# A change to a kernel

A Trainium2 kernel in raw Bass. Each change is traced through the code before it is run; then its result is given, and at the end why.

## The inputs

From the reference program:

~~~python
D_MODEL = 1024
BATCH = 1
SEQ = 512
DEPTH = 2
HEAD_DIM = 64
GROUP_HEADS = 4
GROUP_WIDTH = GROUP_HEADS * HEAD_DIM
N_GROUPS = 4
MIX_WIDTH = N_GROUPS * GROUP_WIDTH
BLOCK = 128
NEG_INF = -1e30
FOX_H = GROUP_HEADS
FOX_BIAS_INIT = 3.0
MLA_H = GROUP_HEADS
MLA_Q_RANK = D_MODEL // 4
MLA_KV_RANK = D_MODEL // 8
MLA_NOPE = HEAD_DIM
MLA_ROPE = HEAD_DIM // 2
MLA_V = HEAD_DIM
ROPE_THETA = 10000.0
SB_H = GROUP_HEADS
SWA_H = GROUP_HEADS
SWA_KV_H = 2
WINDOW = 128
D_FF = ((8 * D_MODEL + 767) // 768) * 256
ALPHA = (2.0 * DEPTH) ** 0.25
BETA = (8.0 * DEPTH) ** -0.25
SPLIT_SIZES = (
    FOX_H * HEAD_DIM, FOX_H * HEAD_DIM, FOX_H * HEAD_DIM, FOX_H,
    MLA_Q_RANK, MLA_KV_RANK, MLA_ROPE,
    SB_H * HEAD_DIM, SB_H * HEAD_DIM, SB_H * HEAD_DIM,
    SWA_H * HEAD_DIM, SWA_KV_H * HEAD_DIM, SWA_KV_H * HEAD_DIM,
)
IN_WIDTH = sum(SPLIT_SIZES)
MIX_WIDTH_2 = D_MODEL
DA_WIDTH = MIX_WIDTH_2 // 2
SC_WIDTH = MIX_WIDTH_2 // 4
DA_HEAD_DIM = 64
Q_BLOCK = 128
def setup_inputs(seed=0):
    out = dict(first_inputs(seed))
    for name, value in second_inputs(seed + 1).items():
        if name != "x":
            out[name + "_2"] = value
    return out
def setup_inputs(seed=0):
    import zlib
    import numpy as np
    out = dict(_drawn_inputs(seed))
    spreads = {}
    factors = {'fox_b_f': 26.392,
     'mla_g_q': 8.0,
     'mla_g_kv': 4.183,
     'swa_sinks': 3.68,
     'mix_g': 2.832,
     'ffn1_norm_2': 4.28,
     'lam_k1_2': 5.857,
     'lam_k2_2': 8.0,
     'subln_gain_2': 20.45,
     'lru_conv_b_2': 13.626,
     'lru_ba_2': 170.939,
     'lru_bx_2': 64.0,
     'ffn2_norm_2': 6.345,
     'final_norm_2': 21.102,
     'mix_norm_2': 3.077,
     'lru_wa_2': 3.109}
    for name, (base, spread) in spreads.items():
        noise = np.random.default_rng([zlib.crc32(name.encode()), seed]).standard_normal(out[name].shape)
        drawn = base * np.exp(spread * noise) if base else spread * noise
        out[name] = __import__('jax').numpy.asarray(drawn.astype(out[name].dtype))
    for name, factor in factors.items():
        out[name] = (out[name] * factor).astype(out[name].dtype)
    return out
~~~

## The kernel

This version passes the check below. Parts that the changes do not touch are left out, as marked.

~~~python
from contextlib import ExitStack, contextmanager
import math
import numpy as np
import concourse.bass as bass
from concourse import mybir
F32 = mybir.dt.float32
F32R = mybir.dt.float32r
ALU = mybir.AluOpType
ACT = mybir.ActivationFunctionType
AX = mybir.AxisListType
P = 128
D = 1024
S = 512
DEPTH = 2
HD = 64
DC = D // P
# ... lines 17 to 23 left out
SLOTS = 4
UNIT = 8 * P
# ... lines 26 to 84 left out
    for key, begin, end in DIFF_FILLERS:
# ... lines 86 to 90 left out
    return next((key for key, _, end in DIFF_FILLERS if end == n), None)
# ... lines 92 to 103 left out
    for key, begin, end in FILLERS:
# ... lines 105 to 109 left out
    return next((key for key, _, end in FILLERS if end == n), None)
# ... lines 111 to 113 left out
def t5_parts(bank):
    out = []
    for m in range(8):
        lo, hi = max(m * T5W, bank * S), min((m + 1) * T5W, (bank + 1) * S)
        if lo < hi:
            out.append((m, lo - bank * S, slice(lo - m * T5W, hi - m * T5W)))
# ... lines 120 to 146 left out
class Signal:
    def __init__(self, counts, sem, name, credit=0):
        self.counts, self.sem, self.name, self.credit = counts, sem, name, credit
# ... lines 150 to 157 left out
        for key in mine:
# ... lines 159 to 166 left out
        if self.here(key) in known:
            return self.here(key)
        return key if key in known else next(k for k in ((layer, DEPTH - 1, key) for layer in LAYERS) if k in known)
    def done(self, key, n=1):
        key = self.here(key)
        assert key not in self.events, (self.name, key)
        self.total += n
        self.events[key] = [self.total, {}]
        self.open[-1].append(key)
        self.counts.found[self.name] = self.events
        return self.sem, n
    def number(self, key, rounds=None):
        known = self.counts.known
        return self.count(self.find(key), rounds) if known else 1
# ... lines 181 to 186 left out
    def after(self, key, rounds=None):
        return self.sem, self.number(key, rounds)
    def before(self, key):
        return self.sem, self.number(key) - self.credit
    def carried(self, first, again):
        if not self.counts.known:
            return self.sem, 1
        layer, l = self.counts.lap
        return self.sem, self.count((layer, l - 1, again)) if l else self.number(first)
    def slot(self, key, depth):
        if not self.counts.known:
            return 0
        value, loops = self.counts.known[self.name][self.find(key)]
        assert all(each % depth == 0 for each, _ in loops.values()), (self.name, key, loops)
        return (value - self.credit - 1) % depth
def build(nc, t, known):
    counts = Counts(known)
    loop = counts.loop
    with ExitStack() as ctx:
# ... lines 206 to 211 left out
        def signal(name, credit=0):
            s = Signal(counts, ctx.enter_context(nc.semaphore(name)), name, credit)
            counts.signals.append(s)
            return s
        resid = sb("resid", [P, DC, S])
        raw = sb("raw", [P, SLOTS, UNIT])
        w_hi = sb("w_hi", [P, SLOTS, UNIT], F32R)
        w_lo = sb("w_lo", [P, SLOTS, UNIT], F32R)
# ... lines 220 to 240 left out
        xn_hi, xn_lo = overlay(("xn_hi", [P, DC, S], F32R), ("xn_lo", [P, DC, S], F32R))
        sb("place_of_xn", [P, 2 * DC * S])
        h_hi, h_lo = overlay(("h_hi", [P, FC, S], F32R), ("h_lo", [P, FC, S], F32R))
        (qmix, fox_k, fox_v, sb_k, sw_v, swa_k, mla_q, mla_k, mla_v, alibi, cq, rope,
         lat_hi, lat_lo) = overlay(
            ("qmix", [P, DC, S], F32), ("fox_k", [P, 2, S], F32), ("fox_v", [P, TT, 256], F32),
            ("sb_k", [P, 2, S], F32), ("sw_v", [P, TT, 384], F32), ("swa_k", [P, S], F32),
            ("mla_q", [P, 4, S], F32), ("mla_k", [P, 4, S], F32), ("mla_v", [P, TT, 256], F32),
            ("alibi", [P, 4, 256], F32R), ("cq", [P, 3, S], F32), ("rope", [P, 4, S], F32),
            ("lat_hi", [P, 3, S], F32R), ("lat_lo", [P, 3, S], F32R))
        _, probs, probs_t = overlay(("kept_through_attention", [P, 30, S], F32), ("probs", [P, 8, S], F32),
                                    ("probs_t", [P, 2, turned_at(TT), P], F32))
        group_squares = fox_k
        mix2, mix_hi, mix_lo_place, probs2, probs2_t, t5_hi, gate_i = overlay(
            ("mix2", [P, DC, S], F32), ("mix_hi", [P, DC, S], F32R), ("mix_lo", [P, DC, S], F32R),
            ("probs2", [P, 8, S], F32), ("probs2_t", [P, 2, turned_at(TT), P], F32), ("t5_hi", [P, 8, 256], F32R),
            ("gate_i", [P, 2, S], F32))
        _, da_k, mix_hi_late, da_v, _, sc_c, factor_squared, lru_x, lru_g, xr, gate_r, _, _, mix_lo_heads = overlay(
            ("mix2_again", [P, DC, S], F32), ("da_k", [P, 4, S], F32), ("mix_hi_late", [P, 4, S], F32),
            ("da_v", [P, TT, S], F32), ("mix_lo_late", [P, 4, S], F32), ("sc_c", [P, 2, S], F32),
            ("factor_squared", [P, 2, S], F32), ("lru_x", [P, 2, S], F32), ("lru_g", [P, 2, S], F32), ("xr", [P, 2, S], F32),
            ("gate_r", [P, 2, S], F32), ("gap", [P, S], F32), ("t5_hi_again", [P, 8, 256], F32),
            ("mix_lo_heads", [P, 3, S], F32R))
        sc_x = mix_hi_late[:, 0:2, :]
        lru_a, lru_w = work[:, 0:2, :], work[:, 2, :].rearrange("p (m k) -> p m k", k=P)
        def mix_lo_of(c):
            return mix_lo_heads[:, c, :] if c < 3 else mix_lo_place[:, c, :]
        bucket_of, rel, rel_far, rel_rows, rel_hi, rel_lo, bucket_r, _, t5_row = overlay(
            ("bucket_of", [P, T5W], F32), ("rel", [P, 8], F32), ("rel_far", [P, 8], F32),
            ("rel_rows", [P, 8, P], F32), ("rel_hi", [P, 8, P], F32R), ("rel_lo", [P, 8, P], F32R),
            ("bucket_r", [P, T5W], F32R), ("kept_for_queries", [P, 2288], F32), ("t5_row", [P, 8, T5W], F32))
        sb("place_of_h", [P, 2 * FC * S])
        bank_a = [ctx.enter_context(nc.psum_tensor(f"bank_a{i}", [P, S], F32)) for i in range(2)]
        bank_v = [ctx.enter_context(nc.psum_tensor(f"bank_v{i}", [P, S], F32)) for i in range(2)]
        bank_s = [ctx.enter_context(nc.psum_tensor(f"bank_s{i}", [P, S], F32)) for i in range(4)]
        stat_bank = bank_s[3]
        out_in_scores = bank_s[1]
        def first_place(c, s):
            return ln_square[:, c % 2, HALVES[(c // 2) % 2 if s else 0]]
        def factor_banks(s):
            return bank_s[1 + s], bank_s[0 if s else 3]
        running_sum, running_squares = bank_s[2], bank_s[3]
        def latent_rows_bank(n):
            return bank_s[2 + n]
        def final_column(tile):
            return (bank_s[3], bank_s[3], bank_s[1], bank_s[2])[tile][:, tile % 2:tile % 2 + 1]
        def final_factor(s):
            return bank_s[3 if s else 0][:, HALVES[0]]
        def mix_row_bank(g):
            return bank_s[0] if g == 2 else bank_s[3]
        t5_dram = t["t5_rows"]
        def as_r(ap):
            return ap.bitcast(F32R)
        raw_in = [signal(f"raw_in{u}") for u in range(SLOTS)]
        const_in = signal("const_in")
        rel_in = signal("rel_in")
        x_in = [signal(f"x_in{c}") for c in range(DC)]
        par_in = signal("par_in")
        par2_in = signal("par2_in")
        lru_in = signal("lru_in")
        t5_out = signal("t5_out")
        out_done = signal("out_done")
        fills = signal("fills")
        hi_split = signal("hi_split")
# ... lines 305 to 310 stand in the diff
        a_read = signal("a_read", 2)
        s_read = signal("s_read", 4)
        x_hi = signal("x_hi")
        squared = signal("squared")
        rooted = signal("rooted")
        affine = signal("affine")
        gated = signal("gated")
        act_step = signal("act_step")
        first_hi = signal("first_hi")
        v_read = signal("v_read", 2)
        end_read = signal("end_read")
        x_lo = signal("x_lo")
        value = signal("value")
        centered = signal("centered")
        scaled = signal("scaled")
        factor_ready = signal("factor_ready")
        row_max = signal("row_max")
        probs_ready = signal("probs_ready")
        added = signal("added")
        product = signal("product")
        dve_step = signal("dve_step")
        def last_read(key):
            return act_step.after((*key, "read")) if key in BEFORE_SINKS else s_read.after(key)
        def row_bank(h):
            return bank_s[s_read.slot(("diff", 3, TT - 1, h % 2), 4)]
        def early_end_bank(c):
            return bank_s[s_read.slot(("diff", 3, TT - 2, c), 4)]
        def end_kept(c):
            return (end_read if c < 2 else v_read).after(("wout", c))
        block = ctx.enter_context(nc.Block())
        @block.sync
        def _(sp):
            for kind, n in HEAD:
                if kind == "x" and n >= X_ON_ACT:
                    sp.dma_start(resid[:, n, :], t["x"][n]).then_inc(*x_in[n].done("x", 16))
                elif kind == "w":
                    sp.dma_start(raw[:, n, :], t["w_stream"][0, n]).then_inc(*raw_in[n].done("head", 16))
            for name, dest in (("rel", rel[0:BUCKETS, :]), ("rel_far", rel_far[0:BUCKETS, :]),
                               ("bucket_of", bucket_of[0:BUCKETS + 1, :])):
                sp.dma_start(dest, t[name]).then_inc(*rel_in.done(name, 16))
            for name, dest in (("ident", ident[:, :]), ("mask", work[:, 0, 0:P]), ("strict", work[:, 0, P:2 * P])):
                sp.dma_start(dest, t[name]).then_inc(*const_in.done(name, 16))
            with loop(sp, "stream", UNITS // SLOTS - 1) as i:
                for u in range(SLOTS):
                    sp.wait_ge(*w_split.before(("unit", u)))
                    sp.dma_start(raw[:, u, :], t["w_stream"][i + 1, u]
                                 ).then_inc(*raw_in[u].done("unit", 16))
            for s, cut in enumerate(HALVES):
                for c in range(0, DC, 2):
                    sp.wait_ge(*scaled.after(("final", c + 1, s)))
                    sp.dma_start(t["out"][:, c:c + 2, cut], resid[:, c:c + 2, cut]).then_inc(*out_done.done(("out", c, s), 16))
            sp.wait_ge(*out_done.after(("out", DC - 2, 1)))
        @block.gpsimd
# ... lines 364 to 369 stand in the diff
            pool.wait_ge(*fills.after("ones"))
            with loop(pool, "stream", UNITS // SLOTS - 1):
                for u in range(SLOTS):
                    pool.wait_ge(*raw_in[u].after("unit"))
                    for n, (left, cut) in enumerate(((half_used, slice(0, UNIT // 2)), (w_used, slice(UNIT // 2, UNIT)))):
                        pool.wait_ge(left.sem, w_split.before(("unit", u))[1])
# ... lines 376 to 383 stand in the diff
                pe.wait_ge(*a_read.before(key))
                return bank_a[a_read.slot(key, 2)]
            def v_bank(key):
                pe.wait_ge(*v_read.before(key))
                return bank_v[v_read.slot(key, 2)]
            def s_banks(keys):
                pe.wait_ge(*s_read.before(keys[-1]))
                return [bank_s[s_read.slot(key, 4)] for key in keys]
# ... lines 392 to 397 stand in the diff
                return pe.matmul(out, lhs_lo, rhs_hi, start=False, stop=last)
# ... lines 399 to 407 stand in the diff
                        inside[c]()
                    mm = mm3(b[:, :], *w_tile(u, c), hi[:, c, :], lo[:, c, :], c == 0, c == DC - 1)
                    if c == DC // 2 - 1:
                        mm.then_inc(*half_used.done(key))
                mm.then_inc(*w_used.done(key))
            def is_split(tag):
                return lambda c: x_lo.after((tag, c))
            def project_rows(tag, n_units, cols):
                per = DC // n_units
                banks = []
                for n in range(n_units):
                    u = unit((tag, "unit", n))
                    for tile in range(TT):
                        if n == 0:
                            banks.append((v_bank if tile % 2 else a_bank)((tag, tile)))
                        cut = slice(tile * P, (tile + 1) * P)
                        for k in range(per):
                            c = n * per + k
                            mm = mm3(banks[tile][:, 0:cols], xn_hi[:, c, cut], xn_lo[:, c, cut],
                                     *w_tile(u, k, cols), c == 0, c == DC - 1)
                            if tile == TT - 1 and k == per // 2 - 1:
                                mm.then_inc(*half_used.done((tag, "unit", n)))
                        if n == n_units - 1 and tile < TT - 1:
                            mm.then_inc(*sums.done((tag, tile)))
                    mm.then_inc(*w_used.done((tag, "unit", n)))
            def token_sums(key, source, n=0, bank=stat_bank):
                for tile in range(TT):
                    mm = pe.matmul(bank[:, n + tile:n + tile + 1], source[:, tile * P:(tile + 1) * P],
                                   ones[:, 0:1], start=True, stop=True, skip_group_check=True)
                mm.then_inc(*sums.done(key))
            def to_rows(out, column, tiles=TT):
                for t in range(tiles):
                    ins = pe.transpose(out[:, t * P:(t + 1) * P], small[:, column + t:column + t + 1].to_broadcast([P, P]),
                                       ident[:, :])
                return ins
            def spread(tag, groups=1):
                pe.wait_ge(*factor_ready.after(tag))
                for g in range(groups):
                    to_rows(bank_s[g], g * TT).then_inc(*sums.done((tag, "spread", g)))
            def square_sums(tag, wait=None, source=work[:, 2, :]):
                pe.wait_ge(*(wait or added.after((tag, DC - 1))))
                token_sums((tag, "sum"), source)
            def early_sums(tag, ready, source):
                pe.wait_ge(*ready)
                token_sums((tag, "sum"), source, 0, a_bank(tag))
            def ln_shift_sum(tag):
                pe.wait_ge(*added.after((tag, "first")))
                pe.matmul(bank_s[0][:, :], shift_weights[:, :], shift_source[:, :], start=True, stop=True
                          ).then_inc(*sums.done((tag, "shift")))
            def ln_stats(tag, s):
                late = range(LN_HALVED[tag], DC) if s else ()
                last = LN_HALVED[tag] - 1 if s else DC - 1
                of_sums = [(ln_sum, added.after(ln_key(tag, last, s, tag, "sum")))]
                of_squares = [(ln_squares, added.after(ln_key(tag, last, s, tag, "squares")))]
                for c in late:
                    of_sums.append((resid[:, c, :], v_read.after(ln_key(tag, c, s))))
                    of_squares.append((ln_square[:, c % 2, :], squared.after(ln_key(tag, c, s, tag))))
                for n, sources in enumerate((of_sums, of_squares)):
                    for _, ready in sources:
                        pe.wait_ge(*ready)
                    for t in range(2):
                        column = bank_s[0][:, 4 * s + 2 * n + t:4 * s + 2 * n + t + 1]
                        tile = slice((2 * s + t) * P, (2 * s + t + 1) * P)
                        for k, (source, _) in enumerate(sources):
                            mm = pe.matmul(column, source[:, tile], ones[:, 0:1], start=k == 0, stop=k == len(sources) - 1,
                                           skip_group_check=True)
                mm.then_inc(*sums.done((tag, "stats", s)))
            def ln_spread(tag, s):
                for n, name in enumerate(("rstd", "offset")):
                    pe.wait_ge(*factor_ready.after((tag, name, s)))
                    to_rows(factor_banks(s)[n][:, HALVES[1]], 16 * s + 10 + 2 * n, 2).then_inc(*sums.done((tag, name, s)))
            def out_chunks(bank, c, ks):
                u = w_used.slot(("wo", c), SLOTS)
                for k in ks:
                    if c == 0 or k < OUTS_IN_STREAM:
                        pe.wait_ge(*x_lo.after(("mixnorm", k)))
                    mm = mm3(bank[:, :], *w_tile(u, k), xn_hi[:, k, :], xn_lo[:, k, :], k == 0, k == DC - 1)
                    if k == DC // 2 - 1:
                        mm.then_inc(*half_used.done(("wo", c)))
                return mm
            def project_out(tag):
                banks = [v_bank(("wo", 0)), None, out_in_scores]
                def chunks(c, ks):
                    return out_chunks(banks[c], c, ks)
                unit(("wo", 0))
                chunks(0, range(0, 4))
                early_sums("swa", added.after(("swa", "squares")), group_squares[:, 0, :])
                unit(("wo", 1))
                banks[1] = v_bank(("wo", 1))
                chunks(1, range(0, 4))
                chunks(0, range(4, 6))
                chunks(1, range(4, 6))
                mix_row(3)
                chunks(2, range(OUTS_IN_STREAM, 6))
                for c in range(OPEN_OUTS):
                    chunks(c, range(6, 8)).then_inc(*w_used.done(("wo", c)))
                for c in range(OPEN_OUTS, DC - 2):
                    u = unit(("wo", c))
                    b = v_bank(("wo", c))
                    for k in range(DC):
                        if c == OPEN_OUTS and k == 4:
                            ln_shift_sum(tag)
                        mm = mm3(b[:, :], *w_tile(u, k), xn_hi[:, k, :], xn_lo[:, k, :], k == 0, k == DC - 1)
                        if k == DC // 2 - 1:
                            mm.then_inc(*half_used.done(("wo", c)))
                    mm.then_inc(*w_used.done(("wo", c)))
                used = [unit(("wo", c)) for c in (DC - 2, DC - 1)]
                for s, cut in enumerate(HALVES):
                    for c, u in zip((DC - 2, DC - 1), used):
                        b = v_bank(("wo", c, s))
                        for k in range(DC):
                            if s == 1 and c == DC - 2 and k == 4:
                                ln_stats(tag, 0)
                            if s == 1 and c == DC - 1 and k == 0:
                                ln_spread(tag, 0)
                            mm = mm3(b[:, cut], *w_tile(u, k), xn_hi[:, k, cut], xn_lo[:, k, cut], k == 0, k == DC - 1)
                            if s == 1 and k == DC // 2 - 1:
                                mm.then_inc(*half_used.done(("wo", c)))
                        mm.then_inc(*(w_used.done(("wo", c)) if s else sums.done(("wo", c, s))))
            FIRST_HIDDEN = ((("gate0", 0), a_bank), (("up0", 0), v_bank), (("gate0", 1), a_bank), (("up0", 1), v_bank))
            def project_halves(tag, keys, wait, stats, spread_factors):
                units, banks = {}, {}
                def chunk(n, c, s):
                    key, bank = keys[n]
# ... lines 532 to 538 stand in the diff
                        mm.then_inc(*half_used.done(key))
                    if s == 1 and c == DC - 1:
                        mm.then_inc(*w_used.done(key))
                for piece in LN_STARTS[tag]:
                    if piece == "stats":
                        stats()
                    elif piece == "factors":
                        spread_factors()
                    else:
                        chunk(*piece, 0)
                for at in range(DC + LN_LAG):
                    for first, c in ((0, at), (2, at - LN_LAG)):
                        if 0 <= c < DC:
                            chunk(first, c, 1)
                            chunk(first + 1, c, 1)
            def project_first(keys):
                units, banks = {}, {}
                for n in range(DC + (len(keys) - 1) * HEAD_LAG):
                    for p, (key, bank) in enumerate(keys):
                        c = n - p * HEAD_LAG
                        if not 0 <= c < DC:
                            continue
                        if p == 0:
                            pe.wait_ge(*x_lo.after(("in1", c)))
                        if c == 0:
                            units[key], banks[key] = unit(key), bank(key)
                        mm = mm3(banks[key][:, :], *w_tile(units[key], c), xn_hi[:, c, :], xn_lo[:, c, :], c == 0, c == DC - 1)
                        if c == DC // 2 - 1:
                            mm.then_inc(*half_used.done(key))
                        if c == DC - 1:
                            mm.then_inc(*w_used.done(key))
            def final_sums(s, opened, closed):
                for tile in (2, 3, 0, 1):
                    column, rows = final_column(tile), slice(tile * P, (tile + 1) * P)
                    if tile // 2 in opened:
                        pe.matmul(column, work[:, 2, rows], ones[:, 0:1], start=True, stop=False, skip_group_check=True)
                    if tile // 2 in closed:
                        mm = pe.matmul(column, work[:, (DC - 1) % 2, rows], ones[:, 0:1], start=False, stop=True,
                                       skip_group_check=True)
                mm.then_inc(*sums.done(("final", "sum", s)))
            def final_spread(s):
                pe.wait_ge(*factor_ready.after(("final", s)))
                to_rows(final_factor(s), 32 + 2 * s, 2).then_inc(*sums.done(("final", "spread", s)))
            def down(tag, norm=None, done=1):
                for c in range(DC):
                    halves = HALVES if norm and c == DC - 1 else (slice(0, S),)
                    for s, cut in enumerate(halves):
                        key = (tag, "down", c, s) if len(halves) > 1 else (tag, "down", c)
                        b = v_bank(key)
# ... lines 588 to 593 stand in the diff
                                pe.wait_ge(*x_lo.after((tag, f"h{f // 2}", f % 2)))
                            elif c == 0:
                                pe.wait_ge(*x_lo.after((tag, "h", f % 2), f // 2 - done))
                            mm = mm3(b[:, cut], *w_tile(u, i % 8), h_hi[:, f, cut], h_lo[:, f, cut], f == 0, f == FC - 1)
                            if s == len(halves) - 1 and (i % 8 == 3 and f < FC - 1 or i % 8 == 4 and f == 0):
                                mm.then_inc(*half_used.done((tag, "wd", i // 8)))
                            if i % 8 == 7 and s == len(halves) - 1:
                                mm.then_inc(*w_used.done((tag, "wd", i // 8)))
                            elif f == FC - 1:
                                mm.then_inc(*sums.done(key))
                            if s == 1 and f == 4 and norm != "final":
                                ln_stats(norm, 0)
                            if s == 1 and f == 8 and norm != "final":
                                ln_spread(norm, 0)
                            if s == 1 and f == 4 and norm == "final":
                                pe.wait_ge(*added.after(("final", DC - 2)))
                                pe.wait_ge(*squared.after(("final", DC - 1, 0)))
                                final_sums(0, (0, 1), (0,))
                            if s == 1 and f == 12 and norm == "final":
                                final_spread(0)
                    if norm and norm != "final" and c == 2:
                        ln_shift_sum(norm)
            def ffn_rest(tag, done=1):
                with loop(pe, tag, FC // 2 - done):
                    for k in range(2):
                        project((tag, "gate", k), a_bank)
                        project((tag, "up", k), v_bank)
            def ffn(tag, split, stats, norm=None):
                project((tag, "gate0", 0), a_bank, split)
                project((tag, "up0", 0), v_bank, inside={3: lambda: square_sums(*stats)})
                project((tag, "gate0", 1), a_bank, inside={2: lambda: spread(stats[0])})
                project((tag, "up0", 1), v_bank)
                ffn_rest(tag)
                down(tag, norm)
            def ffn_halves(tag):
                def first_sums():
                    with counts.within("layer1", DEPTH - 1):
                        ready = added.after(("first", DC - 1, 1))
                    square_sums("rms1", ready, ln_sum[:, :])
                project_halves("ln2", [((tag, *part), bank) for part, bank in FIRST_HIDDEN],
                               lambda c, s: x_lo.after(("ln2", c, s)), *late_half("ln2", "layer1", DEPTH - 1))
                project((tag, "gate1", 0), a_bank, inside={3: first_sums})
                project((tag, "up1", 0), v_bank, inside={4: lambda: spread("rms1")})
                project((tag, "gate1", 1), a_bank)
                project((tag, "up1", 1), v_bank)
                ffn_rest(tag, 2)
                down(tag, None, 2)
            def bias_table():
                pe.wait_ge(*rel_in.after("bucket_of"))
                pe.wait_ge(*dve_step.after("rel_lo"))
                rows = slice(0, BUCKETS + 1)
                for n in range(6):
                    b = bank_s[n] if n < 4 else a_bank(("t5", n))
                    for m, at, cut in t5_parts(n):
                        out = b[:, at:at + cut.stop - cut.start]
                        pe.matmul(out, rel_hi[rows, m, :], bucket_r[rows, cut], start=True, stop=False)
                        mm = pe.matmul(out, rel_lo[rows, m, :], bucket_r[rows, cut], start=False, stop=True)
                    mm.then_inc(*sums.done(("t5", n)))
            def late_half(tag, layer, l):
                def stats():
                    with counts.within(layer, l):
                        ln_stats(tag, 1)
                def spread_factors():
# ... lines 657 to 715 left out
            def sv_chunks(tile, chunks):
                first = w_used.slot(("sv", "unit", 0), SLOTS)
                assert first + 3 <= SLOTS
                rows_hi, rows_lo = (w[:, first:first + 3, :].rearrange("p s c -> p (s c)") for w in (w_hi, w_lo))
                cut = slice(tile * P, (tile + 1) * P)
                for c in chunks:
                    if tile == 0 and c in (0, 2, 5):
                        unit(("sv", "unit", (0, 2, 5).index(c)))
# ... lines 724 to 726 left out
                    if tile == TT - 1 and c in (1, 3, 6):
                        mm.then_inc(*half_used.done(("sv", "unit", (1, 3, 6).index(c))))
                    if tile == TT - 1 and c in (2, 5, 7):
                        mm.then_inc(*w_used.done(("sv", "unit", (2, 5, 7).index(c))))
                    elif c == DC - 1:
                        mm.then_inc(*sums.done(("sv", tile)))
            def filler(n):
# ... lines 734 to 741 left out
                u = unit(key) if 0 in chunks else w_used.slot(key, SLOTS)
# ... lines 743 to 768 left out
            def attention():
                scores = dict(fox=fox_scores, mla=mla_scores, stick=stick_scores, swa=swa_scores)
                for n in range(len(STREAM) + TURN_LAG + 1):
# ... lines 772 to 780 left out
                    if n == len(STREAM):
                        unit(("wo", 2))
# ... lines 783 to 796 left out
            def diff():
                def scores(item):
# ... lines 799 to 801 left out
                    banks = s_banks([("diff", h, i, m) for m in range(2)])
                    for m, b in enumerate(banks):
                        pe.matmul(b[:, 0:n], mix2[half(m), h, cut], da_k[half(m), h, 0:n], start=True, stop=True)
                    for m, b in enumerate(banks):
# ... lines 806 to 819 left out
                def filler(n):
# ... lines 821 to 825 left out
                    u = unit(key) if 0 in chunks else w_used.slot(key, SLOTS)
# ... lines 827 to 832 left out
                banks = {}
                def end_chunks(c, ks):
                    u = w_used.slot(("wout", c), SLOTS)
                    for k in ks:
                        if c == 0:
                            pe.wait_ge(*x_lo.after(("subln", k)))
                        mm = mm3(banks[c][:, :], *w_tile(u, END_ORDER.index(k)), mix_hi[:, k, :], mix_lo_of(k),
# ... lines 840 to 843 left out
                def open_end(c):
                    unit(("wout", c))
                    if c < 2:
                        pe.wait_ge(*s_read.after(("diff", 3, TT - 2, 1)))
                    banks[c] = early_end_bank(c) if c < 2 else v_bank(("wout", c))
# ... lines 849 to 895 left out
                for c in range(OPEN_ENDS, DC):
                    u = unit(("wout", c))
# ... lines 898 to 903 left out
            pe.sem_inc(w_used.sem, SLOTS)
            pe.sem_inc(half_used.sem, SLOTS)
            pe.wait_ge(*fills.after("ones"))
            for l in counts.laps("layer1"):
# ... lines 908 to 924 left out
                u = unit("uq")
# ... lines 926 to 934 left out
                u = unit("ukv")
# ... lines 936 to 941 left out
                for n, tiles in enumerate(UV_TILES):
                    b = latent_rows_bank(n)
                    for k, tile in enumerate(tiles):
                        cut = slice(tile * P, (tile + 1) * P)
                        mm = mm3(b[:, k * 256:(k + 1) * 256], lat_hi[:, 2, cut], lat_lo[:, 2, cut],
                                 w_hi[:, u, 512:768], w_lo[:, u, 512:768], True, True)
# ... lines 948 to 952 left out
                project_halves("ln1", [(("ffn", *part), bank) for part, bank in FIRST_HIDDEN],
# ... lines 954 to 996 left out
        def _(act):
            def a_bank(key):
                return bank_a[a_read.slot(key, 2)]
# ... lines 1000 to 1126 left out
            def write_sink(key, n, k):
# ... lines 1128 to 1130 left out
                act.activation(bank_s[s_read.slot(key, 4)][:, at:at + 1], par1[:, C1["sink"] + h:C1["sink"] + h + 1], ACT.Copy
                               ).then_inc(*s_read.done(key))
            def exp_item(key, slot, n, item):
                act.wait_ge(*row_max.after(key))
                b = bank_s[s_read.slot(key, 4)]
                act.activation(slot[:, 0:n], b[:, 0:n], ACT.Exp, bias=small[:, 32 + item:33 + item],
# ... lines 1137 to 1158 left out
            def stick_item(n):
                tag, p, i = item_at(n)
                w = (i + 1) * P
                for k, h in enumerate(PAIRS["stick"][p]):
                    key = ("stick", h, i)
                    b = bank_s[s_read.slot(key, 4)]
# ... lines 1165 to 1220 left out
            act.sem_inc(a_read.sem, 2)
            act.sem_inc(s_read.sem, 4)
# ... lines 1223 to 1228 left out
            for kind, n in HEAD:
# ... lines 1230 to 1232 left out
                else:
                    act.wait_ge(*raw_in[n].after("head"))
                    act.activation(w_hi[:, n, :], raw[:, n, :], ACT.Copy).then_inc(*first_hi.done(n))
# ... lines 1236 to 1240 left out
            for l in counts.laps("layer1"):
# ... lines 1242 to 1275 left out
                for h in range(4):
                    for r, part in ((0, 2), (64, 3)):
                        ins = act.activation(aug_q[r:r + 4, h, :], work[0:4, part, :], ACT.Copy, scale=ident[0:4, h:h + 1])
                ins.then_inc(*act_step.done("aug"))
                for tile in (0, 2):
                    copy_bank(("fv", tile), sums, fox_v[:, tile, :], n=256)
                for h in range(4):
                    act.wait_ge(*(sums.after(("uq", h)) if h < 3 else w_used.after("uq")))
                    act.activation(mla_q[0:HD, h, :], bank_v[v_read.slot(("uq", h), 2)][0:HD, :], ACT.Copy, scale=96.0 ** -0.5
# ... lines 1285 to 1312 left out
            for l in counts.laps("layer2"):
# ... lines 1314 to 1358 left out
                def head_root(first, n):
                    cols = slice(first * TT, (first + n) * TT)
                    act.wait_ge(*dve_step.after(("headvar", first)))
                    act.activation(small[:, 16 + cols.start:16 + cols.stop], small[:, cols], ACT.Sqrt
                                   ).then_inc(*rooted.done(("head", first)))
# ... lines 1364 to 1400 left out
        def _(dve):
            def v_bank(key):
                return bank_v[v_read.slot(key, 2)]
            def step(ins, key):
                ins.then_inc(*dve_step.done(key))
                dve.wait_ge(*dve_step.after(key))
            def split_lo(tag, c, source, hi=xn_hi, lo=xn_lo):
                dve.wait_ge(*x_hi.after((tag, c)))
                dve.tensor_tensor(lo[:, c, :], source, hi[:, c, :].bitcast(F32), ALU.subtract
                                  ).then_inc(*x_lo.done((tag, c)))
            def split_lo_half(tag, c, s):
                dve.wait_ge(*x_hi.after((tag, c, s)))
                dve.tensor_tensor(xn_lo[:, c, HALVES[s]], resid[:, c, HALVES[s]], xn_hi[:, c, HALVES[s]].bitcast(F32),
                                  ALU.subtract).then_inc(*x_lo.done((tag, c, s)))
# ... lines 1415 to 1451 left out
            def gained_lo(tag, column, c):
                dve.wait_ge(*x_hi.after((tag, c)))
                dve.scalar_tensor_tensor(out=xn_lo[:, c, :], in0=resid[:, c, :], scalar=par2[:, column + c:column + c + 1],
                                         in1=xn_hi[:, c, :].bitcast(F32), op0=ALU.mult, op1=ALU.subtract
# ... lines 1456 to 1468 left out
            def norm_ln(tag, ready, last=False):
# ... lines 1470 to 1480 left out
                def add_running(c, s, name, running, kept, first, chunk):
                    closes = (slice(0, S),) if s is not None or c < LN_HALVED[tag] - 1 else (HALVES[0], HALVES[1])
                    for n, part in enumerate(closes):
                        cut = ln_cut(s) if len(closes) == 1 else part
                        out = kept if c == DC - 1 or n == 1 else running
                        ins = dve.tensor_tensor(out[:, cut], (running if first is None else first)[:, cut], chunk[:, cut], ALU.add)
                    ins.then_inc(*added.done(ln_key(tag, c, s, tag, name)))
# ... lines 1488 to 1515 left out
                def split_lo_gained(c, s):
                    dve.wait_ge(*x_hi.after((tag, c, s)))
                    dve.scalar_tensor_tensor(out=xn_lo[:, c, HALVES[s]], in0=resid[:, c, HALVES[s]],
                                             scalar=col(par2, C2, "ffn1", c), in1=xn_hi[:, c, HALVES[s]].bitcast(F32),
                                             op0=ALU.mult, op1=ALU.subtract).then_inc(*x_lo.done((tag, c, s)))
# ... lines 1521 to 1593 left out
            def hidden_lo(tag, k, at, h):
                dve.wait_ge(*x_hi.after((tag, h, k)))
                dve.tensor_tensor(h_lo[:, at, :], work[:, 2 + k:3 + k, :], h_hi[:, at, :].bitcast(F32),
                                  ALU.subtract).then_inc(*x_lo.done((tag, h, k)))
# ... lines 1598 to 1618 left out
            def down_ready(tag, c):
                end = c * FC + FC - 1
                return w_used.after((tag, "wd", end // 8)) if end % 8 == 7 else sums.after((tag, "down", c))
# ... lines 1622 to 1628 left out
            def final_norm():
# ... lines 1630 to 1636 left out
                for s, cut in enumerate(HALVES):
# ... lines 1638 to 1640 left out
                    for tile in (2 * s, 2 * s + 1):
                        ins = dve.tensor_scalar(small[:, tile:tile + 1], final_column(tile), 1.0 / D, 1e-6, ALU.mult, ALU.add)
                    ins.then_inc(*dve_step.done(("final", "var", s)))
# ... lines 1644 to 1657 left out
            def largest(n):
                tag, p, i = item_at(n)
                width = min(i + 1, 2) * P + 1 if tag == "swa" else (i + 1) * P
                for k, h in enumerate(PAIRS[tag][p]):
# ... lines 1662 to 1664 left out
                    dve.tensor_reduce(small[:, at:at + 1], bank_s[s_read.slot(key, 4)][:, 0:width], AX.X, ALU.max, negate=True
                                      ).then_inc(*row_max.done(key))
            def normalize(n):
# ... lines 1668 to 1673 left out
                for k, h in enumerate(heads_of):
                    slot = probs[:, (2 * n + k) % 8, 0:width]
                    dve.tensor_scalar(slot, slot, small[:, 96 + at + k:97 + at + k], None, ALU.mult
# ... lines 1677 to 1689 left out
            def keep_filler(key):
                if key[0] == "sv":
                    tile = key[1]
                    dve.wait_ge(*(sums.after(key) if tile < TT - 1 else w_used.after(("sv", "unit", 2))))
# ... lines 1694 to 1745 left out
            def mix_apply_chunk(c):
# ... lines 1747 to 1752 left out
                ins = dve.scalar_tensor_tensor(out=work[:, c % 4, :], in0=qmix[:, c, :], scalar=col(par1, C1, "mix_g", c),
                                               in1=b[:, :], op0=ALU.mult, op1=ALU.mult)
                if c % 2 == 0:
                    ins.then_inc(*value.done(("mixnorm", c)))
                else:
                    ins.then_inc(*(v_read.done(("mixrow", g)) if g < EARLY_ROWS else scaled.done(("mixnorm", c))))
# ... lines 1759 to 1767 left out
            dve.sem_inc(v_read.sem, 2)
            for kind, n in HEAD:
                if kind == "x":
                    split_lo("in1", n, resid[:, n, :])
                else:
                    dve.wait_ge(*first_hi.after(n))
                    dve.tensor_tensor(w_lo[:, n, :], raw[:, n, :], w_hi[:, n, :].bitcast(F32), ALU.subtract
                                      ).then_inc(w_split.sem, 1)
# ... lines 1776 to 1778 left out
            dve.tensor_tensor(rel[0:BUCKETS, :], rel[0:BUCKETS, :], rel_far[0:BUCKETS, :], ALU.subtract
# ... lines 1780 to 1787 left out
            dve.tensor_tensor(rel_lo[rows, :, :], rel_rows[rows, :, :], rel_hi[rows, :, :].bitcast(F32), ALU.subtract
                              ).then_inc(*dve_step.done("rel_lo"))
            dve.wait_ge(*act_step.after("strict_r"))
            for l in counts.laps("layer1"):
# ... lines 1792 to 1824 left out
                step(dve.scalar_tensor_tensor(out=work[0:4, 2, :], in0=work[0:4, 0, :], scalar=0.0,
                                              in1=work[0:4, 1, :], op0=ALU.min, op1=ALU.subtract), "log_f")
# ... lines 1827 to 1838 left out
                step(dve.tensor_tensor(work[0:4, 3, :], cum[0:4, :], work[0:4, 2, :], ALU.subtract), "cum_lo")
                for r, part in ((0, 2), (64, 3)):
                    ins = dve.tensor_scalar(aug_k[r + 32:r + 36, :], work[0:4, part, :], -1.0, None, ALU.mult)
                ins.then_inc(*dve_step.done("aug"))
                for tile in (1, 3):
                    dve.wait_ge(*(sums.after(("fv", 1)) if tile == 1 else w_used.after(("fv", "unit", 1))))
# ... lines 1845 to 1876 left out
            for l in counts.laps("layer2"):
                ffn_scaled("ffn1", "rms1", 1 if l else 2)
                down("ffn1", lambda c: gained_lo("rms2", C2["mix"], c))
                for m, (q, k) in enumerate((("lq1", "lk1"), ("lq2", "lk2"))):
                    ins = dve.tensor_tensor(small[0:HD, 64 + m:65 + m], par2[0:HD, C2[q]:C2[q] + 1],
                                            par2[0:HD, C2[k]:C2[k] + 1], ALU.mult)
                ins.then_inc(*dve_step.done("lam_products"))
# ... lines 1884 to 1896 left out
                for c in range(2):
# ... lines 1898 to 1902 left out
                    for d in (1, 2, 3):
                        ins = dve.scalar_tensor_tensor(out=xr[:, c, d:S], in0=lru_x[:, c, 0:S - d], scalar=w(3 - d),
                                                       in1=xr[:, c, d:S], op0=ALU.mult, op1=ALU.add)
                        step(ins, ("lconv", c, d) if d < 3 else ("xr", c))
# ... lines 1907 to 1922 left out
                step(dve.tensor_tensor(small[:, 68:69], small[:, 67:68], small[:, 66:67], ALU.subtract), "lam0")
                dve.tensor_scalar(small[:, 126:127], small[:, 68:69], par2[:, N2:N2 + 1], None, ALU.subtract
# ... lines 1925 to 1973 left out
                def late_lo(c):
                    dve.wait_ge(*x_hi.after(("subln", c)))
                    dve.tensor_tensor(mix_lo_of(c), mix2[:, c, :], mix_hi[:, c, :].bitcast(F32), ALU.subtract
# ... lines 1977 to 1982 left out
                def head_factors(first, n):
                    cols = slice(first * TT, (first + n) * TT)
                    dve.wait_ge(*rooted.after(("head", first)))
# ... lines 1986 to 1991 left out
                def head_lo(h):
                    dve.wait_ge(*x_hi.after(("subln", h)))
                    dve.tensor_tensor(mix_lo_of(h), work[:, h, :], mix_hi[:, h, :].bitcast(F32), ALU.subtract
# ... lines 1995 to 1997 left out
                dve.tensor_tensor(t5_lo[:, :, :], t5, t5_hi[:, :, :].bitcast(F32), ALU.subtract).then_inc(*dve_step.done("t5_lo"))
                def keep_value_rows(tile):
                    dve.wait_ge(*(sums.after(("v2", 1)) if tile == 1 else w_used.after(("v2", "unit", 3))))
# ... lines 2001 to 2008 left out
                for n in range(len(heads) + 1):
                    if diff_filler_ended(n):
                        keep_diff_filler(diff_filler_ended(n))
                    if n < len(heads):
                        h, i = heads[n]
                        for m in range(2):
                            key, k = ("diff", h, i, m), 32 + 2 * (n % 8) + m
                            dve.wait_ge(*scores_ready.after(key))
                            dve.tensor_reduce(small[:, k:k + 1], bank_s[s_read.slot(key, 4)][:, 0:(i + 1) * P],
                                              AX.X, ALU.max, negate=True).then_inc(*row_max.done(key))
                    if 1 <= n <= len(heads):
                        h, i = heads[n - 1]
                        w, k, slot = (i + 1) * P, 2 * ((n - 1) % 8), (n - 1) % 4 * 2
# ... lines 2022 to 2025 left out
                        step(dve.tensor_scalar(probs2[:, slot, 0:w], probs2[:, slot, 0:w], small[:, 96 + k:97 + k],
                                               None, ALU.mult), ("p0", h, i))
                        dve.scalar_tensor_tensor(out=probs2[:, slot, 0:w], in0=probs2[:, slot + 1, 0:w],
                                                 scalar=small[:, 97 + k:98 + k], in1=probs2[:, slot, 0:w],
# ... lines 2030 to 2079 left out
def _units(a):
# ... lines 2081 to 2085 left out
        cut = dict(zip("fq fk fv fg cq ckv kr sq sk sv wq wk wv".split(), np.split(
            w, np.cumsum([256, 256, 256, 4, 256, 128, 32, 256, 256, 256, 256, 128]), axis=1)))
# ... lines 2088 to 2124 left out
    return np.stack(out).reshape(UNITS // SLOTS, SLOTS, P, UNIT)
# ... lines 2126 to 2191 left out
def program(nc, ins):
    t = {name: nc.dram_tensor(f"in_{name}", a.shape, F32, kind="ExternalInput").ap() for name, a in ins.items()}
# ... lines 2194 to 2198 left out
def kernel(**inputs):
    from concourse import bacc
    from concourse.bass_utils import run_bass_kernel_spmd
    ins = arrays(inputs)
# ... lines 2203 to 2205 left out
    counted = build(draft, program(draft, ins), None)
    nc = fresh()
    build(nc, program(nc, ins), counted)
    r = run_bass_kernel_spmd(nc, [{f"in_{name}": a for name, a in ins.items()}], core_ids=[0])
    y = r.results[0]["out_0"]
    return y.transpose(2, 1, 0).reshape(1, S, D)
~~~

## The check

Each version is built for the chip and then run in the instruction-level simulator with its race detector on. The run must end, and the outputs must be finite and agree with the reference within bounds. A version can fail by a data race, a semaphore race, a deadlock, NaN or inf, wrong values, a read of memory that it has not written, or a refusal by the build. The simulator fills memory that was never written with NaN and refuses most reads of bytes that still belong to an earlier tile.

## Change 1, to the kernel above

~~~diff
--- before.py
+++ after.py
@@ -305,6 +305,7 @@
         w_split = signal("w_split", SLOTS)
         w_used = signal("w_used", SLOTS)
         half_used = signal("half_used", SLOTS)
+        half_split = signal("half_split")
         sums = signal("sums")
         scores_ready = signal("scores_ready")
         turned = signal("turned")
@@ -364,6 +365,8 @@
         def _(pool):
             pool.sem_inc(w_split.sem, SLOTS)
             w_split.done("head", SLOTS)
+            pool.sem_inc(half_split.sem, 2 * SLOTS)
+            half_split.done("head", 2 * SLOTS)
             pool.memset(zero[:, :], 0.0).then_inc(*fills.done("zero"))
             pool.memset(eps_column[:, :], 1e-5).then_inc(*fills.done("eps"))
             pool.memset(ones[:, :], 1.0).then_inc(*fills.done("ones"))
@@ -376,8 +379,8 @@
                         pool.tensor_tensor(zero[:, 1:2], zero[:, 0:1], zero[:, 0:1], ALU.add)
                         pool.tensor_copy(w_hi[:, u, cut], raw[:, u, cut]).then_inc(*hi_split.done(("unit", u, n)))
                         pool.wait_ge(*hi_split.after(("unit", u, n)))
-                        ins = pool.tensor_tensor(w_lo[:, u, cut], raw[:, u, cut], w_hi[:, u, cut].bitcast(F32), ALU.subtract)
-                    ins.then_inc(*w_split.done(("unit", u)))
+                        pool.tensor_tensor(w_lo[:, u, cut], raw[:, u, cut], w_hi[:, u, cut].bitcast(F32), ALU.subtract
+                                           ).then_inc(*(w_split.done(("unit", u)) if n else half_split.done(("unit", u))))
         @block.tensor
         def _(pe):
             def a_bank(key):
@@ -392,6 +395,9 @@
             def unit(key):
                 pe.wait_ge(w_split.sem, w_used.number(key))
                 return w_used.slot(key, SLOTS)
+            def first_half(key):
+                pe.wait_ge(half_split.sem, w_used.number(key))
+                return w_used.slot(key, SLOTS)
             def mm3(out, lhs_hi, lhs_lo, rhs_hi, rhs_lo, first, last):
                 pe.matmul(out, lhs_hi, rhs_hi, start=first, stop=False)
                 pe.matmul(out, lhs_hi, rhs_lo, start=False, stop=False)
@@ -399,9 +405,11 @@
             def w_tile(u, k, n=P):
                 return w_hi[:, u, k * n:(k + 1) * n], w_lo[:, u, k * n:(k + 1) * n]
             def project(key, bank, wait=None, hi=xn_hi, lo=xn_lo, inside={}):
-                u = unit(key)
+                u = first_half(key)
                 b = bank(key)
                 for c in range(DC):
+                    if c == DC // 2:
+                        unit(key)
                     if wait:
                         pe.wait_ge(*wait(c))
                     if c in inside:
@@ -532,7 +540,9 @@
                     if n == 0:
                         pe.wait_ge(*wait(c, s))
                     if key not in units:
-                        units[key], banks[key] = unit(key), bank(key)
+                        units[key], banks[key] = first_half(key), bank(key)
+                    if s == 0 and c == DC // 2:
+                        unit(key)
                     cut = HALVES[s]
                     mm = mm3(banks[key][:, cut], *w_tile(units[key], c), xn_hi[:, c, cut], xn_lo[:, c, cut], c == 0, c == DC - 1)
                     if s == 1 and c == DC // 2 - 1:
@@ -588,6 +598,8 @@
                         for f in range(FC):
                             i = c * FC + f
                             if i % 8 == 0 and s == 0:
+                                first_half((tag, "wd", i // 8))
+                            if i % 8 == 4 and s == 0:
                                 unit((tag, "wd", i // 8))
                             u = w_used.slot((tag, "wd", i // 8), SLOTS)
                             if c == 0 and f < 2 * done:
~~~

### Trace

1. Hunks in order.
- Signals: new semaphore `half_split`, credit 0.
- Pool start: `pool.sem_inc(half_split.sem, 2 * SLOTS)` and `half_split.done("head", 2 * SLOTS)`.
- Pool stream loop: the `w_lo` subtract of n=0 now increments `half_split`, that of n=1 increments `w_split`.
- Tensor helpers: `first_half(key)` waits on `half_split` for `w_used.number(key)`.
- `project`: `first_half` at the start, `unit(key)` at c=4.
- `project_halves`: `first_half` at a key's first chunk, `unit(key)` at s=0, c=4.
- `down`: `first_half` at i%8==0, `unit` at i%8==4, both at s=0.
Buffers touched: `w_hi` and `w_lo`, four slots of 1024 columns.

2. Numbering. `slot` computes `value - self.credit - 1`, so a signal's first single `done` yields credit+1. `w_used` has credit 4: unit j (from 0) has number 5+j. `w_split` has credit 4, then "head" adds 4, so "head" ends at 8 and stream unit j=4 is 9. The real semaphore gets 4 from `pool.sem_inc` and one per head unit from the Vector engine's `then_inc(w_split.sem, 1)`, 8 in all.
`half_split` has credit 0, "head" adds 8 and the real semaphore receives 8 from the one `sem_inc`. Stream unit 4 is 9, unit 5 is 10, unit j is 5+j. `first_half` for unit j waits for 5+j. Is it one off anywhere? Unit 4 waits for 9, which only its own first-half subtract supplies; unit 100 waits for 105, which is 8+97. The mixture of credit 0 and `2 * SLOTS` therefore matches `w_used`.

3. The increments on Pool. For u, n=0: copy to `w_hi[:, u, 0:512]`, `then_inc(*hi_split.done(("unit", u, 0)))`, wait on it, subtract into `w_lo[:, u, 0:512]` with `half_split`. For n=1 the same on 512:1024 with `w_split`. The conditional expression evaluates only one `done` per n, so each key is recorded once per body and the "key not in self.events" assertion holds.
Does `half_split` also cover `w_hi`? The subtract is issued only after the `hi_split` wait, so its completion follows the copy's. The Trainium skill's GPSIMD page says an instruction completes when all eight cores are done and writes have landed, so an increment attached to the subtract means the half is in SBUF.
Does `w_split` still cover the first half, now that n=0 is separate? It was already a separate instruction without an increment. Each core pops its instructions in order and owns its partitions, so all cores finishing n=1 implies all finished n=0. That closes, and the next raw load, which waits on `w_split.before`, keeps its old order.

4. Semaphore cleanliness. Every `half_split` increment comes from Pool: 8 by the sequencer, then one at a time by subtracts. A wait for 9 needs the eight and the first subtract; no second engine adds to it. The three units of engine-side increments arrive in stream order, so no wait can be met by the wrong unit.

5. The head units j=0..3. Their `w_lo` is written by the Vector engine, which increments only `w_split`. `half_split` is already 8, so `first_half` for numbers 5..8 passes without waiting for that engine. Would any head unit be read through `first_half`? `project_first` still calls `unit(key)`, with waits 5, 6, 7, 8. If its key list has four entries, all four head units are covered. The call's key list is in lines left out. The helper's two bank kinds, with two banks each, fit four keys, and `HEAD` carries one weight per slot as `raw[:, n, :]` shows. Even with fewer keys, the tensor engine first waits for `x_lo.after(("in1", c))` up to c=7, and the Vector engine splits x and weights in one `HEAD` order; whether the last weight precedes the last x there is not printed. No printed line puts a head unit behind `first_half`, so this remains the residual doubt rather than a fault.

6. `project`. c=0 reads columns 0:128 of slot u, c=3 reads 384:512: all first half. At c=4 `unit(key)` waits for `w_split` ≥ 5+j before 512:640 is read. The wait stands ahead of `inside[c]()` and `mm3`, so c=4..7 are covered. `half_used.done` at c=3 and `w_used.done` at c=7 stay once each. `w_used.number(key)` read twice before `done` gives the same value, as it comes from the `known` table; in the draft it is 1.
In `ffn_rest` the project stands in a loop; the wait's value carries the same loop expression as the earlier `unit`, now used twice. Only two more waits per unit arise.

7. Overlap in SBUF. While the tensor engine reads 0:512 of slot u, Pool writes 512:1024 of the same slot: disjoint columns. Can Pool rewrite 0:512 early? For stream unit j it waits for `half_used` ≥ 5+j-4 = 1+j, the number of unit j-4, whose c=3 matmul gives it. In-order matmuls cover c=0..2 as well, per the Trainium skill's TensorE page: matmuls start and complete in program order. The second half waits for `w_used` in the same way. Closed.

8. `project_halves`. Chunks of s=0 come from `LN_STARTS`, left out; chunks of s=1 follow, c=0..7. For a key walked c=0,1,...,7 at s=0, `first_half` fires at c=0 and `unit` at c=4, and s=1 comes after both. Four units may be open together: key 1's `first_half` may precede key 0's `unit`, which is harmless because each wait is on its own number. `c == 0` opens each bank with `start`, so c=0 must be first; the order of the remaining c is in the omitted list.

9. `down`. D_FF = 11*256 = 2816, so FC=22 and i runs to 175, 22 units. First: i=0 `first_half`, i=4 `unit`. Middle, crossing a column: unit 2 has i=16..23; i=16 and 20 are f=16, 20 in c=0, while i=22 starts c=1. Last, with split halves at c=7: unit 19 begins at i=152, which is c=6, f=20, s=0, so `first_half` fires; i=154 is c=7, f=0; i=156 at s=0 brings `unit`. Units 20 and 21 get i=160/164 and 168/172 at s=0. At s=1 no wait is repeated, but s=0 has passed both. Second-half tiles i%8=4..7 are always preceded by the i%8==4 wait.

10. Hang. From the tensor engine Pool needs only `half_used` and `w_used` of unit j-4, and in `project`, `project_halves` and `down` the tensor engine now waits for less at each start and for the same at the middle. Unit j's second half needs nothing that the tensor engine issues after its c=3 chunk for j, since j-4 is finished earlier. In `down` at c=7, units 19, 20 and 21 are held through s=1: three of four slots, as before. No cycle arises.

11. Weighing. No operand, shape or bank is new, and one semaphore is added. The riskiest access is a read of columns 0:512 before its split; it is closed for stream units by `half_split` reaching 5+j, and for head units by `unit(key)` in `project_first`. The unseen key list and `LN_STARTS` leave small doubt; if either failed, a data race would come first. The forecast is a pass.

Verdict before the run: it passes the check (chance of passing: 88 in 100).

### Result

The version passed the check. It also gave the right result on a Trainium2 chip.

## Why change 1 passed

A near version deadlocked:

~~~text
DeadlockException: Deadlock detected!
simulate(): machine quiescent with 24 timeline(s) still parked — deadlock:
  core 0 I-11863: parked on SemWait { wait: SyncWait { sync_type: semaphore, id: 122, ant_name: Some("w_used"), wait_mode: sem_ge_imm, wait_value: Some(9), wait_reg: None }, receive_overhead_ns: 8 }
  core 0 I-14068: parked on SemWait { wait: SyncWait { sync_type: semaphore, id: 125, ant_name: Some("sums"), wait_mode: sem_ge_imm, wait_value: Some(8), wait_reg: None }, receive_overhead_ns: 7 }
[cut]
~~~

From that version to this one:

~~~diff
--- before.py
+++ after.py
@@ -366,6 +366,6 @@
             pool.sem_inc(w_split.sem, SLOTS)
             w_split.done("head", SLOTS)
-            pool.sem_inc(half_split.sem, SLOTS)
-            half_split.done("head", SLOTS)
+            pool.sem_inc(half_split.sem, 2 * SLOTS)
+            half_split.done("head", 2 * SLOTS)
             pool.memset(zero[:, :], 0.0).then_inc(*fills.done("zero"))
             pool.memset(eps_column[:, :], 1e-5).then_inc(*fills.done("eps"))
~~~

The riskiest place is the starting value of `half_split`, because `first_half` borrows its number from another signal: `pe.wait_ge(half_split.sem, w_used.number(key))`. `w_used` is declared with credit `SLOTS`, so its units are numbered 5, 6, 7, 8 for the four head slots and 9 for the first unit that Pool splits. `half_split` must therefore stand at 8 before Pool's first increment. Pool gives one increment per streamed unit and none for the head units, which the Vector engine splits and reports on `w_split` alone. `pool.sem_inc(half_split.sem, 2 * SLOTS)` supplies both fours: the credit and the head. Streamed unit j then brings the semaphore to 5+j, the value its reader waits for.

The near version added only `SLOTS`. Its first streamed half would raise the semaphore to 5 while the reader wants 9, so each wait is met only by the first half of the unit four places later. Pool can run only four slots ahead: to refill a slot it needs `half_used` and `w_used` of the unit still being waited for. The message shows a wait for `w_used` at 9, the first streamed unit's number, and one for `sums` at 8; the instruction parked on `half_split` is likely in the cut part. The counting rule comes from the code.

The trace in hindsight. Step 2 decided it: it recounted `half_split` as 8 plus one per streamed unit against `w_used` numbers 5+j, the very constant the near version has wrong. Step 4 is false in "three units of engine-side increments": the code gives one `half_split` increment per streamed unit, for every streamed unit. Step 6 is false in "two more waits per unit": `project` made one wait per unit before the change and makes two after it, which is one more. Step 9's "s=0 has passed both" for unit 19 holds, since i=152 falls in c=6 and i=156 in the s=0 pass of c=7. Step 5 rested on the key list of `project_first` and step 8 on `LN_STARTS`, both left out; the pass settles for the simulated run that no head unit is read through `first_half` too early and that the order of pieces is safe. Step 10's absence of a cycle is confirmed too.

To carry over. When a new semaphore is waited on with another signal's numbers, add up that signal's credit and every unit that the new semaphore's producer never reports, and check that the initial increment equals the sum.
